# A change to a kernel

A Trainium2 kernel in Tile for eight cores. Each change is traced through the code before it is run; then its result is given, and at the end why.

## The inputs

From the reference program:

~~~python
D_MODEL = 1024
BATCH = 1
SEQ = 1024
DEPTH = 2
HEAD_DIM = 64
MIX_WIDTH = 1024
A_HEADS = 4
A_KV_HEADS = 2
B_HEADS = 4
B_QK_DIM = 32
B_V_DIM = 64
C_HEADS = 4
C_Q_LORA = 256
C_KV_LORA = 128
C_NOPE = 64
C_ROPE = 32
C_V_DIM = 64
D_HEADS = 4
DILATED_CONFIGS = ((128, 1), (512, 4), (2048, 16))
D_FF = 2816
GRID_W = 64
Q_BLOCK = 128
ROPE_THETA = 10000.0
NORM_EPS = 1e-6
IN_SPLITS = (
    A_HEADS * HEAD_DIM, A_KV_HEADS * HEAD_DIM, A_KV_HEADS * HEAD_DIM,
    B_HEADS * 2 * B_QK_DIM, B_HEADS * 2 * B_QK_DIM, B_HEADS * B_V_DIM,
    C_Q_LORA, C_KV_LORA, C_ROPE,
    D_HEADS * HEAD_DIM, D_HEADS * HEAD_DIM, D_HEADS * HEAD_DIM,
)
IN_WIDTH = sum(IN_SPLITS)
kernel_name = 'hybrid_parallel_heads_encoder'
_drawn_inputs = setup_float32
def setup_float32(seed: int = 0) -> dict:
    key = jax.random.key(0)
    ks = jax.random.split(key, 26)
    f32 = jnp.float32
    def nrm(k, shape, fan_in):
        return jax.random.normal(k, shape, f32) * fan_in ** -0.5
    def gain(k, n):
        return 1.0 + 0.02 * jax.random.normal(k, (DEPTH, n), f32)
    return {
        'x': jax.random.normal(ks[0], (BATCH, SEQ, D_MODEL), f32),
        'norm1_g': gain(ks[1], D_MODEL),
        'w_in': nrm(ks[2], (DEPTH, D_MODEL, IN_WIDTH), D_MODEL),
        'a_qn_g': gain(ks[3], HEAD_DIM),
        'a_kn_g': gain(ks[4], HEAD_DIM),
        'b_qn_g': gain(ks[5], B_QK_DIM),
        'b_kn_g': gain(ks[6], B_QK_DIM),
        'b_lam_q1': 0.1 * jax.random.normal(ks[7], (DEPTH, B_QK_DIM), f32),
        'b_lam_k1': 0.1 * jax.random.normal(ks[8], (DEPTH, B_QK_DIM), f32),
        'b_lam_q2': 0.1 * jax.random.normal(ks[9], (DEPTH, B_QK_DIM), f32),
        'b_lam_k2': 0.1 * jax.random.normal(ks[10], (DEPTH, B_QK_DIM), f32),
        'b_sub_g': gain(ks[11], B_V_DIM),
        'c_qa_g': gain(ks[12], C_Q_LORA),
        'c_kva_g': gain(ks[13], C_KV_LORA),
        'c_wqb': nrm(ks[14], (DEPTH, C_Q_LORA, C_HEADS * (C_NOPE + C_ROPE)), C_Q_LORA),
        'c_wkvb': nrm(ks[15], (DEPTH, C_KV_LORA, C_HEADS * (C_NOPE + C_V_DIM)), C_KV_LORA),
        'c_qn_g': gain(ks[16], C_NOPE + C_ROPE),
        'c_kn_g': gain(ks[17], C_NOPE + C_ROPE),
        'd_qn_g': gain(ks[18], HEAD_DIM),
        'd_kn_g': gain(ks[19], HEAD_DIM),
        'w_out': nrm(ks[20], (DEPTH, MIX_WIDTH, D_MODEL), MIX_WIDTH),
        'norm2_g': gain(ks[21], D_MODEL),
        'w_up': nrm(ks[22], (DEPTH, D_MODEL, 2 * D_FF), D_MODEL),
        'conv_w': nrm(ks[23], (DEPTH, 3, 2 * D_FF), 3),
        'conv_b': 0.02 * jax.random.normal(ks[24], (DEPTH, 2 * D_FF), f32),
        'w_down': nrm(ks[25], (DEPTH, D_FF, D_MODEL), D_FF),
    }
def setup_float32(seed=0):
    import zlib
    import numpy as np
    out = dict(_drawn_inputs(seed))
    spreads = {}
    factors = {'norm1_g': 2.96,
     'a_qn_g': 8.0,
     'a_kn_g': 8.0,
     'b_qn_g': 5.798,
     'b_kn_g': 5.506,
     'b_lam_k1': 2.882,
     'b_lam_q2': 5.293,
     'b_lam_k2': 8.0,
     'b_sub_g': 4.718,
     'c_qa_g': 8.0,
     'c_kva_g': 8.0,
     'c_qn_g': 8.0,
     'c_kn_g': 8.0,
     'd_qn_g': 8.0,
     'd_kn_g': 8.0,
     'norm2_g': 2.705,
     'conv_b': 2.761}
    for name, (base, spread) in spreads.items():
        noise = np.random.default_rng([zlib.crc32(name.encode()), seed]).standard_normal(out[name].shape)
        drawn = base * np.exp(spread * noise) if base else spread * noise
        out[name] = jnp.asarray(drawn.astype(out[name].dtype))
    for name, factor in factors.items():
        out[name] = (out[name] * factor).astype(out[name].dtype)
    return out
def setup_inputs():
    return {k: jnp.asarray(v).astype(jnp.bfloat16) for k, v in setup_float32(0).items()}
~~~

## The kernel

This version passes the check below. Parts that the changes do not touch are left out, as marked.

~~~python
import math
from contextlib import ExitStack
import numpy as np
import concourse.bass as bass
from concourse import mybir
F16 = mybir.dt.float16
F32 = mybir.dt.float32
BF = mybir.dt.bfloat16
AF = mybir.ActivationFunctionType
OP = mybir.AluOpType
AX = mybir.AxisListType
P = 128
EPS = 1e-6
GROUPS = [list(range(8))]
RING = 18
MASKED = 30000.0
def input_shard_spec():
    return {"x": (None, ("core_a", "core_b", "hbm"), None)}
def _tables():
    pos = np.arange(1024, dtype=np.float64)
    freq = 1.0 / (10000.0 ** (np.arange(0, 32, 2, dtype=np.float64) / 32))
    def cs(ang):
        c, s = np.cos(ang), np.sin(ang)
        return np.concatenate([c, c], -1), np.concatenate([-s, s], -1)
    cr, sr = cs((pos // 64)[:, None] * freq)
    cc, sc = cs((pos % 64)[:, None] * freq)
    cm, sm = cs(pos[:, None] * freq)
# ... lines 28 to 37 left out
def kernel(tc, ins, outs):
    nc = tc.nc
    with (
        tc.sbuf_pool(name="const", bufs=1) as cp,
        tc.sbuf_pool(name="ring", bufs=RING) as ring,
        tc.sbuf_pool(name="work", bufs=1) as wp,
    ):
        _body(tc, nc, ins, outs[0], cp, ring, wp)
def _body(tc, nc, ins, out, cp, ring, wp):
    V, S, G, T = nc.vector, nc.scalar, nc.gpsimd, nc.tensor
# ... lines 48 to 55 left out
    def big(name="big"):
        return bigpool[0].tile([P, 1024], F32, name=name, tag="big", bufs=2)
    def acc(name="acc"):
        return bigpool[0].tile([P, 512], F32, name=name, tag="sm", bufs=4)
    def small16(name="sm16"):
        return bigpool[0].tile([P, 8, 128], F16, name=name, tag="sm", bufs=4)
    def small32(name="sm32"):
        return bigpool[0].tile([P, 512], F32, name=name, tag="sm", bufs=4)
    def sqt(name="sq"):
        return wp.tile([P, 512], F32, name=name, tag="sq", bufs=2)
    def t2(name="t2"):
        return wp.tile([P, 1024], F16, name=name, tag="t2", bufs=5)
    def tiny(n, name="tiny"):
        return wp.tile([P, n], F32, name=name, tag="tiny%d" % n, bufs=4)
    def wview(name, l, c0, c1, k0, k1):
        return ins[name][l].rearrange("(k p) n -> p k n", p=P)[:, k0:k1, c0:c1]
    def nload(name, l):
        t = wp.tile([P, 1024], BF, name=name, tag="ng", bufs=2)
        nc.sync.dma_start(out=t[:], in_=ins[name][l].partition_broadcast(P))
        return t
    gr = {}
    def bload(name, n, eng=nc.sync):
        t = cp.tile([P, 2, n], BF, name="g_" + name)
        eng.dma_start(out=t[:], in_=ins[name][:, :].partition_broadcast(P))
        gr[name] = t
    PROJ = ([(0, 512)], [(512, 1024)], [(1024, 1280), (2208, 2464)], [(1280, 1696)], [(1696, 2208)])
    PAIRS = (0, 2, 6, 4)
    EARLY = RING - 4
    class Stream:
        def __init__(self):
            self.items, self.order, self.tiles, self.auto = [], [], {}, False
            self.issued, self.nring, self.used_ring, self.pos, self.limit = 0, 0, 0, 0, 0
        def issue(self):
# ... lines 89 to 91 left out
            if spill is None:
                t = ring.tile([P, 2048], BF, name="w", tag="w")
# ... lines 94 to 98 left out
            for o, n, k, src in fn:
                nc.sync.dma_start(out=t[:, o:o + n].rearrange("p (a b) -> p a b", a=k), in_=src)
        def pump(self, n=1000):
            while n > 0 and self.issued < self.limit:
                spill = self.items[self.order[self.issued]][1]
                if spill is None and self.nring - self.used_ring >= RING:
                    return
                self.issue()
                n -= 1
        def get(self):
            if self.pos and self.tiles[self.pos - 1][1]:
                self.used_ring += 1
            if self.auto:
                self.pump()
            while self.pos not in self.tiles:
                self.issue()
            t, _ = self.tiles[self.pos]
            self.pos += 1
            return t
    ws = Stream()
    marks = []
    def plan(l):
        mk = {}
        for cols in PROJ:
            for kh in range(2):
                parts = []
                width = sum(c1 - c0 for c0, c1 in cols)
                o = 0
                for c0, c1 in cols:
                    parts.append((o, 4 * (c1 - c0), 4, wview("w_in", l, c0, c1, 4 * kh, 4 * kh + 4)))
                    o += 4 * (c1 - c0)
                ws.items.append((parts, None))
        mk["in"] = len(ws.items)
        for k2 in PAIRS:
            ws.items.append(([(0, 2048, 2, wview("w_out", l, 0, 1024, k2, k2 + 2))], None))
        mk["out"] = len(ws.items)
        for it in range(11):
            for sd in range(2):
                c0 = 2816 * sd + 256 * it
                ws.items.append(([(0, 2048, 8, wview("w_up", l, c0, c0 + 256, 0, 8))], None))
        mk["up"] = len(ws.items)
        for j in range(11):
            parts = []
            u = 4 * j
            while u < 4 * j + 4:
                q, kk = u // 11, u % 11
                n = min(4 * j + 4 - u, 11 - kk)
                parts.append((512 * (u - 4 * j), 512 * n, 2 * n,
                              wview("w_down", l, 256 * q, 256 * q + 256, 2 * kk, 2 * kk + 2 * n)))
                u += n
            ws.items.append((parts, (lambda j=j: dslot(j)) if j < 10 else None))
        mk["down"] = len(ws.items)
        u0, u1 = mk["out"], mk["up"]
        ws.order += list(range(len(ws.order), u0 + EARLY)) + [u1, u1 + 1, u1 + 2] + list(range(u0 + EARLY, u1))
        mk["mixer"] = len(ws.order)
        ws.order += list(range(u1 + 3, mk["down"]))
        marks.append(mk)
    def dslot(j):
        e, i = [(eA, 0), (eB, 0), (eB, 1), (eCl, 0), (eCl, 1), (eD, 0), (eD, 1), (eC, 0), (eC, 1), (eC, 2)][j]
        return e[:].rearrange("p r f -> p (r f)")[:, 2048 * i:2048 * i + 2048].bitcast(BF)
    plan(0)
    plan(1)
    ws.limit = marks[0]["in"]
    x16 = wp.tile([P, 1024], BF, name="x16", tag="t2", bufs=5)
    nc.sync.dma_start(out=x16[:], in_=ins["x"][0])
    n1g = [None, None]
    n2g = [None, None]
    n1g[0] = nload("norm1_g", 0)
    ident = cp.tile([P, P], F16, name="ident")
    nc.sync.dma_start(out=ident[:], in_=id_d[:, :])
    ws.pump(2)
    bload("a_qn_g", 64)
    bload("a_kn_g", 64)
    rope = cp.tile([P, 192], F32, name="rope")
    nc.sync.dma_start(out=rope[:], in_=rope_d[bass.ds(pid_s, 1)].rearrange("a p n -> (a p) n"))
    ws.pump(1)
    bload("b_qn_g", 32)
    bload("b_kn_g", 32)
    ws.pump(1)
    bload("c_qa_g", 256)
    bload("c_kva_g", 128)
    ws.pump(1)
    bload("d_qn_g", 64)
    bload("d_kn_g", 64)
    ws.pump(1)
    bload("c_qn_g", 96)
    bload("c_kn_g", 96)
    ws.pump(1)
    for nm, n in (("b_lam_q1", 32), ("b_lam_k1", 32), ("b_lam_q2", 32), ("b_lam_k2", 32), ("b_sub_g", 64)):
        bload(nm, n)
    xf = cp.tile([P, 1024], F32, name="xf")
    G.tensor_copy(xf[:], x16[:])
    biasB = cp.tile([P, 1024], F16, name="biasB")
    biasD = cp.tile([P, 4, 1024], F16, name="biasD")
    identb = cp.tile([P, P], BF, name="identb")
    cwraw = cp.tile([88, 4, 128], BF, name="cwraw")
    def late_loads():
        j0 = (7 - pid_s) * 128
        nc.sync.dma_start(out=biasB[:], in_=bias_d[:, 0, bass.ds(j0, 1024)])
        nc.sync.dma_start(out=biasD[:], in_=bias_d[:, 1:5, bass.ds(j0, 1024)])
        nc.sync.dma_start(out=identb[:], in_=idb_d[:, :])
        for l in range(2):
            nc.sync.dma_start(out=cwraw[44 * l:44 * l + 44, 0:3, :], in_=ins["conv_w"][l].rearrange("t (c p) -> c t p", p=P))
            nc.sync.dma_start(out=cwraw[44 * l:44 * l + 44, 3, :], in_=ins["conv_b"][l].rearrange("(c p) -> c p", p=P))
    mA = cp.tile([P, 258], F16, name="mA")
    mB = cp.tile([P, 516], F16, name="mB")
    mC = cp.tile([P, 1284], F16, name="mC")
    mD = cp.tile([P, 516], F16, name="mD")
    eps = cp.tile([P, 1], F32, name="eps")
    V.memset(eps[:], EPS)
    warm = cp.tile([P, 512], F16, name="warm")
    V.memset(warm[:], 0.0)
    for m in (mA, mB, mC, mD):
        G.memset(m[:], 1.0)
    qpA = cp.tile([P, 2, 2, 128], F16, name="qpA")
    qpB = cp.tile([P, 4, 2, 128], F16, name="qpB")
    qpD = cp.tile([P, 2, 2, 128], F16, name="qpD")
    for m in (qpA, qpB, qpD):
        G.memset(m[:], 0.0)
    eA = cp.tile([P, 8, 258], F16, name="eA")
    eB = cp.tile([P, 8, 516], F16, name="eB")
    eC = cp.tile([P, 8, 772], F16, name="eC")
    eCl = cp.tile([P, 8, 512], F16, name="eCl")
    eD = cp.tile([P, 8, 516], F16, name="eD")
    hmine = cp.tile([P, 8, 2], F16, name="hmine")
    halo = cp.tile([P, 10, 16], F16, name="halo")
    G.memset(halo[:], 0.0)
    tabs = [None, None]
    C_a, S_a, C_m, S_m = rope[:, 0:64], rope[:, 64:128], rope[:, 128:160], rope[:, 160:192]
    def make_tables(l):
        d = {}
        TC = cp.tile([P, 6, 64], F32, name="TC%d" % l, tag="TC")
        TS = cp.tile([P, 6, 64], F32, name="TS%d" % l, tag="TS")
        for h0, h1, g, sc in ((0, 4, gr["a_qn_g"], -0.125), (4, 6, gr["a_kn_g"], 1.0)):
            nh = h1 - h0
            gs = cp.tile([P, 64], F32, name="gsA%d_%d" % (l, h0))
            G.tensor_scalar(gs[:], g[:, l, :], sc, None, OP.mult)
            G.tensor_tensor(TC[:, h0:h1, :], gs[:].unsqueeze(1).to_broadcast([P, nh, 64]),
                            C_a.unsqueeze(1).to_broadcast([P, nh, 64]), OP.mult)
            gsv = gs[:].rearrange("p (a x f) -> p a x f", a=2, x=2)
            sv = S_a.rearrange("p (a x f) -> p a x f", a=2, x=2)
            tv = TS[:].rearrange("p h (a x f) -> p h a x f", a=2, x=2)
            for xx in range(2):
                for aa in range(2):
                    G.tensor_tensor(tv[:, h0:h1, aa, xx, :], sv[:, aa, xx, :].unsqueeze(1).to_broadcast([P, nh, 16]),
                                    gsv[:, aa, 1 - xx, :].unsqueeze(1).to_broadcast([P, nh, 16]), OP.mult)
        d["TC"], d["TS"] = TC, TS
        gB = cp.tile([P, 8, 32], F32, name="gB%d" % l)
        gB0 = cp.tile([P, 32], F32, name="gB0%d" % l)
        G.tensor_tensor(gB0[:], gr["b_qn_g"][:, l, :], gr["b_kn_g"][:, l, :], OP.mult)
        for h in range(4):
            G.tensor_scalar(gB[:, 2 * h:2 * h + 2, :], gB0[:].unsqueeze(1).to_broadcast([P, 2, 32]),
                            -(32 ** -0.5) * 2.0 ** (h + 1), None, OP.mult)
        gD = cp.tile([P, 64], F32, name="gD%d" % l)
        G.tensor_tensor(gD[:], gr["d_qn_g"][:, l, :], gr["d_kn_g"][:, l, :], OP.mult)
        G.tensor_scalar(gD[:], gD[:], -0.125, None, OP.mult)
        gC = cp.tile([P, 96], F32, name="gC%d" % l)
        G.tensor_scalar(gC[:], gr["c_qn_g"][:, l, :], -(96 ** -0.5), None, OP.mult)
        gCk = cp.tile([P, 32], F32, name="gCk%d" % l)
        G.tensor_copy(gCk[:], gr["c_kn_g"][:, l, 64:96])
        for nm, gg in (("q", gC[:, 64:96]), ("k", gCk[:])):
            a = cp.tile([P, 32], F32, name="mC%s%d" % (nm, l))
            b = cp.tile([P, 32], F32, name="mS%s%d" % (nm, l))
            G.tensor_tensor(a[:], gg, C_m, OP.mult)
            G.tensor_tensor(b[:, 0:16], gg[:, 16:32], S_m[:, 0:16], OP.mult)
            G.tensor_tensor(b[:, 16:32], gg[:, 0:16], S_m[:, 16:32], OP.mult)
            d["mC" + nm], d["mS" + nm] = a, b
        gCn = cp.tile([P, 64], F32, name="gCn%d" % l)
        G.tensor_tensor(gCn[:], gC[:, 0:64], gr["c_kn_g"][:, l, 0:64], OP.mult)
        li = 0.8 - 0.6 * math.exp(-0.3 * l)
        gsub = cp.tile([P, 64], F32, name="gsub%d" % l)
        G.tensor_scalar(gsub[:], gr["b_sub_g"][:, l, :], 1.0 - li, None, OP.mult)
        lam2 = cp.tile([P, 2, 32], F32, name="lam2%d" % l)
        G.tensor_tensor(lam2[:, 0, :], gr["b_lam_q1"][:, l, :], gr["b_lam_k1"][:, l, :], OP.mult)
        G.tensor_tensor(lam2[:, 1, :], gr["b_lam_q2"][:, l, :], gr["b_lam_k2"][:, l, :], OP.mult)
        d.update(gB=gB, gD=gD, gCn=gCn, gsub=gsub, lam2=lam2, li=li)
        tabs[l] = d
    def lam_tables(l):
        if True:
            d = tabs[l]
            ls = cp.tile([P, 2], F32, name="ls%d" % l)
            V.reduce_sum(out=ls[:], in_=d["lam2"][:], axis=AX.X)
            S.activation(ls[:], ls[:], AF.Exp)
            lv = cp.tile([P, 2], F32, name="lv%d" % l)
            V.memset(lv[:], 1.0)
            V.scalar_tensor_tensor(lv[:, 1:2], ls[:, 1:2], -d["li"], ls[:, 0:1], OP.add, OP.subtract)
            d["lamv"] = lv
    cw = cp.tile([P, 4, 88], F32, name="cw")
    def conv_tables():
        ps = bigpool[0].tile([P, 4, 128], BF, name="cwT", tag="sm", bufs=4)
        for t in range(4):
            T.transpose(ps[:, t, 0:88], cwraw[:, t, :], identb[0:88, 0:88])
        V.tensor_copy(cw[:], ps[:, :, 0:88])
    I32 = mybir.dt.int32
    def rstd_of(ss, n, dim, name):
        def w(nm):
            return wp.tile([P, n], F32, name=name + nm, tag="rs%s%d" % (nm, n), bufs=3)
# ... lines 296 to 303 left out
    def pool_rstd(ss, n, dim, name):
        def w(nm):
            return wp.tile([P, n], F32, name=name + nm, tag="rs%s%d" % (nm, n), bufs=3)
        u, y, a_ = w("u"), w("y"), w("a")
        V.tensor_scalar(u[:], ss, 1.0 / dim, EPS, OP.mult, OP.add)
        V.tensor_scalar(y[:].bitcast(I32), u[:].bitcast(I32), -0.5, float(0x5F1FFFF9), OP.mult, OP.add)
        for c1, c2 in ((0.703952253 * 2.38924456, 0.703952253), (1.5, 0.5)):
            G.tensor_tensor(a_[:], y[:], y[:], OP.mult)
            G.tensor_tensor(a_[:], a_[:], u[:], OP.mult)
            G.tensor_scalar(a_[:], a_[:], -c2, c1, OP.mult, OP.add)
            G.tensor_tensor(y[:], a_[:], y[:], OP.mult)
        return y
    def act_rstd(ss, n, dim, name):
        u = wp.tile([P, n], F32, name=name + "s", tag="rs_s%d" % n, bufs=3)
        S.activation(u[:], ss, AF.Sqrt, bias=eps[:], scale=1.0 / dim)
        V.reciprocal(u[:], u[:])
        return u
    def act_table(func, after=None):
        t = tiny(1, "tab")
        S.activation(t[:], eps[:] if after is None else after, func, bias=eps[:], scale=0.0)
    def keep_warm(n):
        ps = acc("warm")
        for _ in range(n):
            T.matmul(ps[:], lhsT=warm[:, 0:128], rhs=warm[:], start=True, stop=True)
    def row_rstd(l):
        s1 = tiny(1, "s1")
        if l == 0:
            ss = tiny(2, "ss")
            sq = sqt("sqx")
            S.activation(sq[:], x16[:, 0:512], AF.Square, accum_out=ss[:, 0:1])
            sq = sqt("sqx")
            V.tensor_tensor_reduce(out=sq[:], in0=x16[:, 512:1024], in1=x16[:, 512:1024], scale=1.0, scalar=0.0, op0=OP.mult,
                                   op1=OP.add, accum_out=ss[:, 1:2])
            V.tensor_tensor(s1[:], ss[:, 0:1], ss[:, 1:2], OP.add)
        else:
            V.reduce_sum(out=s1[:], in_=ss4[0][:], axis=AX.X)
        return act_rstd(s1[:], 1, 1024, "rx")
    def transposes(dst_ps, src16, n, width=128):
        for i in range(n):
            T.transpose(dst_ps[0:width, i, :], src16[:, i * width:(i + 1) * width], ident[:])
    def norm1(l, lp):
        src = x16 if l == 0 else xf
        if l:
            keep_warm(12)
        else:
            act_table(AF.Sqrt)
        r = row_rstd(l)
        hts = [wp.tile([P, 8, 130], F16, name="hT%d" % i, tag="hT%d" % i, bufs=1) for i in range(2 - l)]
        hs = [t2("h_%d" % i) for i in range(2 - l)]
        h32 = []
        for hf in range(2):
            c = slice(512 * hf, 512 * hf + 512)
            if l == 0:
                h32.append(lp.tile([P, 512], F32, name="h32", tag="pp", bufs=3))
                V.scalar_tensor_tensor(h32[hf][:], src[:, c], r[:], n1g[l][:, c], OP.mult, OP.mult)
                S.activation(hs[0][:, c], h32[hf][:], AF.Copy)
            else:
                V.scalar_tensor_tensor(hs[0][:, c], src[:, c], r[:], n1g[l][:, c], OP.mult, OP.mult)
        for hf in range(2):
            c = slice(512 * hf, 512 * hf + 512)
            if l == 0:
                V.tensor_tensor(hs[1][:, c], h32[hf][:], hs[0][:, c], OP.subtract)
        for hf in range(2):
            for i in range(2 - l):
                ps = small16()
                for j in range(4):
                    T.transpose(ps[:, j, :], hs[i][:, (4 * hf + j) * 128:(4 * hf + j + 1) * 128], ident[:])
                if i or (l and hf):
                    V.tensor_copy(hts[i][:, 4 * hf:4 * hf + 4, 0:128], ps[:, 0:4, :])
                else:
                    S.activation(hts[i][:, 4 * hf:4 * hf + 4, 0:128], ps[:, 0:4, :], AF.Copy)
        return hts
    def hilo(src, n, l, name):
        hi = t2(name + "hi")
        S.activation(hi[:, 0:n], src, AF.Copy)
        if l:
            return [hi]
        lo = t2(name + "lo")
        G.tensor_tensor(lo[:, 0:n], src, hi[:, 0:n], OP.subtract)
        return [hi, lo]
    def qT_tile(n, name):
        return wp.tile([P, n, 128], F16, name=name, tag=name, bufs=1)
    ET = mybir.EngineType
    def layer(l):
        if l == 0:
            make_tables(0)
        d = tabs[l]
        ctx = ExitStack()
        pctx = ExitStack()
        lp = pctx.enter_context(tc.sbuf_pool(name="mixer", bufs=1, reuse_waits="tile"))
        bigpool[0] = pctx.enter_context(tc.psum_pool(name="bigp", bufs=1, reuse_waits="tile"))
        with tc.manual_schedule(engines={ET.PE, ET.DVE, ET.Activation, ET.SP}):
            mixer(l, d, lp)
        pctx.close()
        ffn(l, ctx)
        ctx.close()
    def mixer(l, d, lp):
        hT = norm1(l, lp)
        sends = [eA, eB, eD, eC] + ([eCl] if l == 0 else [])
        cctx = ExitStack()
        cc = cctx.enter_context(tc.collective(replica_groups=GROUPS, shared_outs=[e[:] for e in sends], sems=len(sends)))
        incs = {}
        def send(i, m):
            incs[i] = cc.remote_dma_broadcast_einops(sends[i][:], m, remote_sem=cc.sems[i], repeat="R p f -> S p R f")
        def recv(i):
            cc.wait_inc(cc.sems[i], incs[i], acquire=[sends[i][:]])
        def proj(ps, cols, parts):
            w2 = [ws.get(), ws.get()]
            n = len(parts) * 8
            wo, po = 0, 0
            left = 4
            for c0, c1 in cols:
                m = c1 - c0
                i = 0
                for k in range(8):
                    for h_ in parts:
                        T.matmul(ps[:, po:po + m], lhsT=h_[:, k, 0:128],
                                 rhs=w2[k // 4][:, wo + (k % 4) * m:wo + (k % 4 + 1) * m], start=i == 0, stop=i == n - 1)
                        i += 1
                        left -= 1
                        if left == 0:
                            left = 4
                            yield
                wo += 4 * m
                po += m
        def run(g):
            for _ in g:
                pass
        ws.auto = False
        ws.pump()
        pA = acc("pA")
        run(proj(pA, PROJ[0], hT))
        qkv = pA[:, 0:384].rearrange("p (h d) -> p h d", h=6)
        sqA = sqt("sqA")
        S.activation(sqA[:, 0:384], pA[:, 0:384], AF.Square)
        t1 = lp.tile([P, 6, 64], F32, name="t1", tag="f0", bufs=1)
        r2 = lp.tile([P, 6, 64], F32, name="r2", tag="f1", bufs=1)
        ssA = tiny(6, "ssA")
        V.tensor_tensor(t1[:], qkv, d["TC"][:], OP.mult)
        V.reduce_sum(out=ssA[:], in_=sqA[:, 0:384].rearrange("p (h d) -> p h d", h=6), axis=AX.X)
        uA = wp.tile([P, 6], F32, name="uA", tag="uA", bufs=2)
        S.activation(uA[:], ssA[:], AF.Sqrt, bias=eps[:], scale=1.0 / 64)
        pv = pA[:, 0:384].rearrange("p (h x f) -> p h x f", x=2, f=16)
        tv = d["TS"][:].rearrange("p h (a x f) -> p (h a) x f", a=2, x=2)
        rv = r2[:].rearrange("p h (a x f) -> p (h a) x f", a=2, x=2)
        for xx in range(2):
            V.tensor_tensor(rv[:, :, xx, :], pv[:, :, 1 - xx, :], tv[:, :, xx, :], OP.mult)
        V.reciprocal(uA[:], uA[:])
        V.tensor_tensor(t1[:], t1[:], r2[:], OP.add)
        S.activation(mA[:, 128:258].rearrange("p (h e) -> p h e", h=2)[:, :, 0:64],
                     pA[:, 384:512].rearrange("p (h d) -> p h d", h=2), AF.Copy)
        qk = t2("qkA")
        V.tensor_tensor(qk[:, 0:256].rearrange("p (g v d) -> p v g d", g=2, v=2),
                        t1[:, 0:4, :].rearrange("p (v g) d -> p v g d", v=2),
                        uA[:, 0:4].rearrange("p (v g) -> p v g", v=2).unsqueeze(3).to_broadcast([P, 2, 2, 64]), OP.mult)
        V.tensor_tensor(qk[:, 256:384].rearrange("p (h d) -> p h d", h=2), t1[:, 4:6, :],
                        uA[:, 4:6].unsqueeze(2).to_broadcast([P, 2, 64]), OP.mult)
        pB = acc("pB")
        run(proj(pB, PROJ[1], hT))
        ps = small16()
        for i in (2, 0, 1):
            T.transpose(ps[:, i, :], qk[:, i * 128:(i + 1) * 128], ident[:])
        S.activation(mA[:, 0:128], ps[:, 2, :], AF.Copy)
        send(0, mA[:, :])
        for v in range(2):
            V.tensor_copy(qpA[64 * v:64 * v + 64, v, :, :], ps[64 * v:64 * v + 64, 0:2, :])
        def qk_norm(ps_, nh, dh, nm, late):
            sq_ = sqt("sq" + nm)
            S.activation(sq_[:], ps_[:], AF.Square)
            ss_ = tiny(2 * nh, "ss" + nm)
            V.reduce_sum(out=ss_[:], in_=sq_[:].rearrange("p (h d) -> p h d", d=dh), axis=AX.X)
            r_ = (pool_rstd if late else act_rstd)(ss_[:], 2 * nh, dh, "r" + nm)
            return r_
        def qk_scale(ps_, r_, nh, dh, gq, nm, late):
            n_ = lp.tile([P, 256], F32, name="n" + nm, tag="f2", bufs=1)
            pv_ = ps_[:].rearrange("p (h d) -> p h d", d=dh)
            o16 = t2("qk" + nm)
            V.tensor_tensor(o16[:, 256:512].rearrange("p (h d) -> p h d", d=dh), pv_[:, nh:, :],
                            r_[:, nh:].unsqueeze(2).to_broadcast([P, nh, dh]), OP.mult)
            V.tensor_tensor(n_[:].rearrange("p (h d) -> p h d", d=dh), pv_[:, 0:nh, :],
                            r_[:, 0:nh].unsqueeze(2).to_broadcast([P, nh, dh]), OP.mult)
            (G if late else V).tensor_tensor(o16[:, 0:256].rearrange("p (h d) -> p h d", d=dh),
                                             n_[:].rearrange("p (h d) -> p h d", d=dh), gq, OP.mult)
            return o16
        def qk_T1(o16, ps2):
            for i in (2, 3, 0, 1):
                T.transpose(ps2[:, i, :], o16[:, i * 128:(i + 1) * 128], ident[:])
            return ps2
        def qk_T2(ps2, m):
            S.activation(m[:, 0:256].rearrange("p (a b) -> p a b", a=2), ps2[:, 2:4, :], AF.Copy)
        def qk_T3(ps2, dh, qp):
            for v in range(P // dh):
                V.tensor_copy(qp[dh * v:dh * v + dh, v, :, :], ps2[dh * v:dh * v + dh, 0:2, :])
        rB_ = qk_norm(pB, 8, 32, "B", False)
        act_table(AF.Exp)
        qkB = qk_scale(pB, rB_, 8, 32, d["gB"][:], "B", False)
        pV = acc("pV")
        run(proj(pV, PROJ[2], [hT[0]]))
        S.activation(mB[:, 256:516].rearrange("p (h e) -> p h e", h=4)[:, :, 0:64],
                     pV[:, 0:256].rearrange("p (h d) -> p h d", h=4), AF.Copy)
        S.activation(mD[:, 256:516].rearrange("p (h e) -> p h e", h=4)[:, :, 0:64],
                     pV[:, 256:512].rearrange("p (h d) -> p h d", h=4), AF.Copy)
        pC = acc("pC")
        run(proj(pC, PROJ[3], hT))
        psB = qk_T1(qkB, small16())
        qk_T2(psB, mB)
        send(1, mB[:, :])
        recv(0)
        def c_lat():
            st["ssc"] = ssc = tiny(4, "ssc")
            sq = sqt("sqc")
            for i, (a, b, sc) in enumerate(((0, 256, 1 / 16), (256, 384, 128 ** -0.5), (384, 416, 1.0))):
                S.activation(sq[:, a:b], pC[:, a:b], AF.Square, scale=sc, accum_out=ssc[:, i:i + 1])
            st["rl"] = pool_rstd(ssc[:, 0:2], 2, 1, "rl")
        cl = lp.tile([P, 416], F32, name="cl", tag="f3", bufs=1)
        def c_cl():
            rl = st["rl"]
            V.scalar_tensor_tensor(cl[:, 0:256], pC[:, 0:256], rl[:, 0:1], gr["c_qa_g"][:, l, :], OP.mult, OP.mult)
            V.scalar_tensor_tensor(cl[:, 256:384], pC[:, 256:384], rl[:, 1:2], gr["c_kva_g"][:, l, :], OP.mult, OP.mult)
            S.activation(cl[:, 384:416], pC[:, 384:416], AF.Copy)
            st["clp"] = hilo(cl[:, 0:384], 384, l, "cl")
        if l == 0:
            lam_tables(0)
        cwq = cp.tile([P, 2, 384], BF, name="cwq", tag="cwq")
        nc.sync.dma_start(out=cwq[:], in_=ins["c_wqb"][l].rearrange("(k p) n -> p k n", p=P))
        cwkv = cp.tile([P, 512], BF, name="cwkv", tag="cwkv")
        nc.sync.dma_start(out=cwkv[:], in_=ins["c_wkvb"][l])
        if l == 0:
            late_loads()
        st = {}
        st["pD"] = acc("pD")
        gD = proj(st["pD"], PROJ[4], hT)
        n2g[l] = nload("norm2_g", l)
        ws.limit = marks[l]["mixer"]
        def gate(m, n):
            nc.sync.keepalive_nop([nc.sync.lower_ap(m)])
            ws.pump(n)
        def pull(n):
            def f():
                for _ in range(n):
                    next(gD, None)
            return f
        def acc16(name):
            return acc(name)[:].bitcast(F16).rearrange("p (a b) -> p a b", a=8)
        def c_T():
            st["ps"] = acc16("clTp")
            for i, c_ in enumerate(st["clp"]):
                for j in range(3):
                    T.transpose(st["ps"][:, 3 * i + j, :], c_[:, j * 128:(j + 1) * 128], ident[:])
        def c_Tc():
            st["clT"] = []
            for i in range(2 - l):
                t = qT_tile(3, "clT%d" % i)
                S.copy(t[:], st["ps"][:, 3 * i:3 * i + 3, :])
                st["clT"].append(t)
        def c_q():
            st["pQ"] = acc("pQ")
            clT = st["clT"]
            i = 0
            for k in range(2):
                for t in clT:
                    T.matmul(st["pQ"][:, 0:384], lhsT=t[:, k, :], rhs=cwq[:, k, :], start=i == 0, stop=i == 2 * len(clT) - 1)
                    i += 1
        def c_kv():
            st["pK"] = acc("pK")
            clT = st["clT"]
            for i, t in enumerate(clT):
                T.matmul(st["pK"][:], lhsT=t[:, 2, :], rhs=cwkv[:], start=i == 0, stop=i == len(clT) - 1)
        def d_norm():
            st["rD"] = qk_norm(st["pD"], 4, 64, "D", True)
        def d_scale():
            st["qkD"] = qk_scale(st["pD"], st["rD"], 4, 64, d["gD"][:].unsqueeze(1).to_broadcast([P, 4, 64]), "D", True)
        def d_T():
            st["ps"] = qk_T1(st["qkD"], acc16("dTp"))
        def d_Tc():
            qk_T2(st["ps"], mD)
            send(2, mD[:, :])
            qk_T3(st["ps"], 64, qpD)
        def c_stat():
# ... lines 583 to 591 left out
            rot = lp.tile([P, 2, 32], F32, name="rot", tag="rot", bufs=1)
# ... lines 593 to 597 left out
        def c_k():
            kvv = st["pK"][:].rearrange("p (h e) -> p h e", h=4)
            r8 = st["r8"]
            kn = lp.tile([P, 4, 96], F32, name="kn", tag="f0", bufs=1)
# ... lines 602 to 605 left out
            qn = lp.tile([P, 4, 96], F32, name="qn", tag="f1", bufs=1)
# ... lines 607 to 610 left out
            qf = lp.tile([P, 4, 96], F32, name="qf", tag="f2", bufs=1)
            qr = lp.tile([P, 4, 32], F32, name="qr", tag="qr", bufs=1)
            G.tensor_tensor(qf[:, :, 0:64], qn[:, :, 0:64], d["gCn"][:].unsqueeze(1).to_broadcast([P, 4, 64]), OP.mult)
# ... lines 614 to 618 left out
            st["qf"] = qf
        def c_kT():
            st["ps"] = acc16("kTp")
            for i, kp in enumerate(st["kparts"]):
                for h in range(4):
                    T.transpose(st["ps"][0:96, 4 * i + h, :], kp[:, h * 96:h * 96 + 96], ident[:])
        def c_kTc():
            for i in range(2 - l):
                off = 772 * i
# ... lines 628 to 630 left out
            if l == 0:
                send(4, mC[:, 772:1284])
        def c_qs():
            st["qparts"] = hilo(st["qf"][:].rearrange("p h e -> p (h e)"), 384, l, "qC")
        qTC = [qT_tile(4, "qTC%d" % i) for i in range(2 - l)]
        def c_qT():
            st["ps"] = acc16("qTp")
            for i, qp in enumerate(st["qparts"]):
                for h in range(4):
                    T.transpose(st["ps"][0:96, 4 * i + h, :], qp[:, h * 96:h * 96 + 96], ident[:])
        def c_qTc():
            for i in range(2 - l):
                V.tensor_copy(qTC[i][0:96], st["ps"][0:96, 4 * i:4 * i + 4, :])
        mix = wp.tile([P, 1024], F16, name="mix", tag="mix", bufs=1)
        obf = wp.tile([P, 4, 64], F32, name="obf", tag="obf", bufs=1)
        def kview(e, n, c0):
            return lambda hf: e[0:n, 4 * hf:4 * hf + 4, c0:c0 + 128]
        def scaled(dst, o, rec, act):
            if act:
                S.activation(dst, o[:, 0:64], AF.Copy, scale=rec[:])
            else:
                V.tensor_scalar(dst, o[:, 0:64], rec[:], None, OP.mult)
        def put(dst):
            return lambda o, rec, act: scaled(dst, o, rec, act)
        def putB(h, s2):
            def f(o, rec, act):
                if s2 == 0:
                    scaled(obf[:, h, :], o, rec, act)
                else:
                    tb = wp.tile([P, 64], F32, name="tb", tag="tb", bufs=2)
# ... lines 661 to 688 left out
        tiles = tA + tB + tD + tC
        NT = len(tiles)
        def e_S(u):
            u["s"] = big("S")
            n = len(u["terms"])
            for hf in range(2):
                for ti, (lh, rf) in enumerate(u["terms"]):
                    T.matmul(u["s"][:, hf * 512:hf * 512 + 512].rearrange("p (r k) -> p r k", r=4), lhsT=lh, rhs=rf(hf),
                             start=ti == 0, stop=ti == n - 1)
# ... lines 698 to 705 left out
        def e_E(u):
            u["p"] = lp.tile([P, 1024], F16, name="p", tag="pp", bufs=3)
            S.activation(u["p"][:], u["s"][:], AF.Exp, bias=u["ng"][:], scale=-1.0)
        def e_X(u):
            u["o"] = small32("pto")
            u["ptv"] = u["o"][:].bitcast(F16).rearrange("p (k q) -> p k q", k=8)
            for i in range(8):
                T.transpose(u["ptv"][:, i, :], u["p"][:, i * 128:(i + 1) * 128], ident[:])
        def e_C(u, act):
            u["pt"] = lp.tile([P, 8, 128], F16, name="pT", tag="pT", bufs=3)
            if act:
                S.activation(u["pt"][:], u["ptv"], AF.Copy)
            else:
                V.tensor_copy(u["pt"][:], u["ptv"])
        def e_PV(u):
            for j in range(8):
                T.matmul(u["o"][:, 0:65], lhsT=u["pt"][:, j, :], rhs=u["ev"][:, j, u["vo"]:u["vo"] + 65],
                         start=j == 0, stop=j == 7)
# ... lines 724 to 732 left out
        mixT = wp.tile([P, 8, 128], F16, name="mixT", tag="t2", bufs=5)
        def mix_T(ii):
            ps = big("mixTp")[:].bitcast(F16).rearrange("p (x a b) -> p x a b", x=2, a=8)
            for n_, i in enumerate(ii):
                x_ = 1 if len(ii) > 1 and n_ == len(ii) - 1 else 0
                for j in range(2):
                    k = PAIRS[i] + j
                    T.transpose(ps[:, x_, 2 * (0 if x_ else n_) + j, :], mix[:, k * 128:(k + 1) * 128], ident[:])
            for n_, i in enumerate(ii):
                x_ = 1 if len(ii) > 1 and n_ == len(ii) - 1 else 0
                k = PAIRS[i]
                (S.copy if x_ else V.tensor_copy)(mixT[:, k:k + 2, :], ps[:, x_, 2 * (0 if x_ else n_):2 * (0 if x_ else n_) + 2, :])
        def out_mm(i):
            if i == 0:
                st["bo"] = [acc("pO%d" % hf) for hf in range(2)]
            w = ws.get()
            for hf in range(2):
                for j in range(2):
                    T.matmul(st["bo"][hf][:], lhsT=mixT[:, PAIRS[i] + j, :],
                             rhs=w[:, 1024 * j + 512 * hf:1024 * j + 512 * hf + 512],
                             start=i == 0 and j == 0, stop=i == 3 and j == 1)
        bg = {}
        def at(t, *fs):
            bg.setdefault(t, []).extend(fs)
        pe = {}
        def pe_at(t, *fs):
            pe.setdefault(t, []).extend(fs)
        if l == 0:
            ws.pump(1)
        at(-2, c_lat)
        pe_at(-1, pull(2 - l))
        at(-1, lambda: qk_T3(psB, 32, qpB))
        pe_at(0, pull(2 - l))
        at(0, c_cl)
        at(1, d_norm)
        pe_at(2, c_T)
        at(2, c_Tc)
        at(3, d_scale)
        pe_at(5, d_T)
        at(5, d_Tc)
        pe_at(6, c_q, c_kv)
        at(6, c_stat)
        at(8, c_k)
        at(9, c_qs)
        pe_at(10, c_kT)
        at(10, c_kTc)
        pe_at(11, c_qT)
        at(11, c_qTc)
        if l == 0:
            at(13, conv_tables)
        at(-2, lambda: gate(mA[:, :], 2))
        at(-1, lambda: gate(mB[:, :], 2))
        at(14, subnorm)
        def tile_at(t):
            return tiles[t] if 0 <= t < NT else None
        waits = {2: [1], 9: [2], 13: [3, 4] if l == 0 else [3]}
        for t in range(-2, NT + 2):
            for i in waits.get(t, []):
                recv(i)
            if t == 9 and l == 0:
                make_tables(1)
            if t == 12 and l == 0:
                lam_tables(1)
            if tile_at(t):
                e_E(tiles[t])
            if tile_at(t + 1):
                e_R(tiles[t + 1])
            for f in pe.get(t, []):
                f()
            if tile_at(t - 1):
                e_X(tiles[t - 1])
            act_c = t % 2 == 0 and t < NT - 1
            if tile_at(t - 2):
                e_PV(tiles[t - 2])
                rec = tiny(1, "rec")
                V.reciprocal(rec[:], tiles[t - 2]["o"][:, 64:65])
            if t >= NT and tile_at(t - 2):
                tiles[t - 2]["fin"](tiles[t - 2]["o"], rec, False)
            if tile_at(t - 1) and not act_c:
                e_C(tiles[t - 1], False)
            if t < NT and tile_at(t - 2):
                tiles[t - 2]["fin"](tiles[t - 2]["o"], rec, not act_c)
            if tile_at(t - 1) and act_c:
                e_C(tiles[t - 1], True)
            if tile_at(t + 2):
                e_S(tiles[t + 2])
            if tile_at(t - 2) and tiles[t - 2]["reg"] is not None:
                gate(tiles[t - 2]["reg"], 2 if tiles[t - 2]["ev"] is eB else 1)
            if t == NT:
                act_table(AF.Sqrt)
                mix_T([0, 1, 2])
                keep_warm(3)
            if t == NT + 1:
                out_mm(0)
                out_mm(1)
            for f in bg.get(t, []):
                f()
        cctx.close()
        mix_T([3])
        out_mm(2)
        out_mm(3)
        keep_warm(8)
        ss = tiny(2, "ss")
        for hf in range(2):
# ... lines 837 to 841 left out
        for hf in range(2):
            c = slice(512 * hf, 512 * hf + 512)
            xg.append(lp.tile([P, 512], F32, name="xg", tag="pp", bufs=3))
# ... lines 845 to 848 left out
        rs = wp.tile([P, 1], F32, name="rs2", tag="rs2", bufs=2)
# ... lines 850 to 854 left out
        h2T = wp.tile([P, 8, 130], F16, name="h2T", tag="hT1", bufs=1)
# ... lines 856 to 869 left out
        ws.limit = marks[l + 1]["in"] if l == 0 else len(ws.items)
        ws.auto = True
        nc.sync.keepalive_nop([nc.sync.lower_ap(hmine[:])])
        with tc.collective(replica_groups=GROUPS, shared_outs=[halo[:, 1:9, :]], sems=1) as c2:
            inc = c2.remote_dma_broadcast_einops(halo[:, 1:9, :], hmine[:].rearrange("p k e -> p (k e)"),
# ... lines 875 to 884 left out
    def ffn(l, ctx):
        h2T = h2Ts[0]
        fp = ctx.enter_context(tc.sbuf_pool(name="ffn", bufs=1, reuse_waits="tile"))
        fpp = ctx.enter_context(tc.psum_pool(name="ffnp", bufs=1, reuse_waits="tile"))
        gT = fp.tile([P, 22, 128], F16, name="gT", tag="gT", bufs=1)
        for it in range(11):
            u16 = fp.tile([P, 4, 128], F16, name="u16", tag="u16", bufs=3)
            for side in range(2):
                w = ws.get().rearrange("p (k c) -> p k c", k=8)
                pu = fpp.tile([P, 512], F32, name="pU", tag="pU", bufs=8)
                for c in range(2):
                    reg = pu[:, 130 * c:130 * c + 130]
                    for k in range(8):
                        T.matmul(reg, lhsT=w[:, k, 128 * c:128 * c + 128], rhs=h2T[:, k, :], start=k == 0, stop=k == 7)
                ts_ = []
                for c in range(2):
                    reg = pu[:, 130 * c:130 * c + 130]
                    ch = 44 * l + 22 * side + 2 * it + c
                    t = fp.tile([P, 128], F32, name="ct", tag="ct", bufs=10)
                    ts_.append(t)
                    S.activation(t[:], reg[:, 1:129], AF.Identity, bias=cw[:, 3, ch:ch + 1], scale=cw[:, 1, ch:ch + 1])
                for c, t in enumerate(ts_):
                    reg = pu[:, 130 * c:130 * c + 130]
                    ch = 44 * l + 22 * side + 2 * it + c
                    V.scalar_tensor_tensor(t[:], reg[:, 0:128], cw[:, 0, ch:ch + 1], t[:], OP.mult, OP.add)
                    V.scalar_tensor_tensor(u16[:, 2 * side + c, :], reg[:, 2:130], cw[:, 2, ch:ch + 1], t[:], OP.mult, OP.add)
            sg = fp.tile([P, 2, 128], F16, name="sg", tag="sg", bufs=2)
# ... lines 912 to 916 left out
        y = wp.tile([P, 1024], BF, name="y", tag="t2", bufs=5)
        if l:
            evs = [ring.tile([P, 2048], BF, name="w", tag="w")[:].rearrange("p (r f) -> p r f", r=8) for _ in range(4)]
            cc = yctx.enter_context(tc.collective(replica_groups=GROUPS, shared_outs=evs, sems=4))
        incs = []
        def gathered(q):
            cc.wait_inc(cc.sems[q], incs[q], acquire=[evs[q]])
            nc.sync.dma_start(out=out[0].rearrange("(r p) n -> p r n", p=P)[:, :, 256 * q:256 * q + 256], in_=evs[q])
# ... lines 925 to 927 left out
        for u in range(44):
# ... lines 929 to 931 left out
            if kk == 0:
                bd = fpp.tile([P, 512], F32, name="pDn%d" % q, tag="pU", bufs=8)
# ... lines 934 to 957 left out
~~~

## The check

Each version is built for the chip and then run in the instruction-level simulator with its race detector on. The run must end, and the outputs must be finite and agree with the reference within bounds. A version can fail by a data race, a semaphore race, a deadlock, NaN or inf, wrong values, a read of memory that it has not written, or a refusal by the build. The simulator fills memory that was never written with NaN and refuses most reads of bytes that still belong to an earlier tile. Tile gives a tile its slot at its first write; tiles of one tag take their slots in the order in which the code first writes them, while other ready work may be reordered; a deadlock over slots is found when the kernel is built. The race detector takes semaphore waits and drains, with what follows from them, as order. Queue order serves between TensorE's matmuls and transposes, except in the row-tile case below; on another engine it does not order a compute instruction's write after an earlier compute instruction's read, whatever the distance. It also counts as data races, when nothing orders them, two engines on one PSUM bank and 32-partition quadrant, reads included; two matmuls from different row tiles of one tiling mode into one bank and quadrant; and two Pool instructions in which different Q7 cores both read or both write the same 16 partitions, the cores being counted from each operand's start partition. A wait on an engine's compute instruction covers its earlier compute instructions. Most reads of SBUF or PSUM bytes last written under another tensor's name are refused, padding included.

## Change 1, to the kernel above

~~~diff
--- before.py
+++ after.py
@@ -158,7 +158,7 @@
         return e[:].rearrange("p r f -> p (r f)")[:, 2048 * i:2048 * i + 2048].bitcast(BF)
     plan(0)
     plan(1)
-    ws.limit = marks[0]["in"]
+    ws.limit = marks[0]["in"] - 2
     x16 = wp.tile([P, 1024], BF, name="x16", tag="t2", bufs=5)
     nc.sync.dma_start(out=x16[:], in_=ins["x"][0])
     n1g = [None, None]
@@ -166,7 +166,7 @@
     n1g[0] = nload("norm1_g", 0)
     ident = cp.tile([P, P], F16, name="ident")
     nc.sync.dma_start(out=ident[:], in_=id_d[:, :])
-    ws.pump(2)
+    ws.pump(1)
     bload("a_qn_g", 64)
     bload("a_kn_g", 64)
     rope = cp.tile([P, 192], F32, name="rope")
@@ -174,18 +174,11 @@
     ws.pump(1)
     bload("b_qn_g", 32)
     bload("b_kn_g", 32)
-    ws.pump(1)
+    ws.pump(6)
     bload("c_qa_g", 256)
     bload("c_kva_g", 128)
-    ws.pump(1)
     bload("d_qn_g", 64)
     bload("d_kn_g", 64)
-    ws.pump(1)
-    bload("c_qn_g", 96)
-    bload("c_kn_g", 96)
-    ws.pump(1)
-    for nm, n in (("b_lam_q1", 32), ("b_lam_k1", 32), ("b_lam_q2", 32), ("b_lam_k2", 32), ("b_sub_g", 64)):
-        bload(nm, n)
     xf = cp.tile([P, 1024], F32, name="xf")
     G.tensor_copy(xf[:], x16[:])
     biasB = cp.tile([P, 1024], F16, name="biasB")
@@ -193,6 +186,10 @@
     identb = cp.tile([P, P], BF, name="identb")
     cwraw = cp.tile([88, 4, 128], BF, name="cwraw")
     def late_loads():
+        bload("c_qn_g", 96)
+        bload("c_kn_g", 96)
+        for nm, n in (("b_lam_q1", 32), ("b_lam_k1", 32), ("b_lam_q2", 32), ("b_lam_k2", 32), ("b_sub_g", 64)):
+            bload(nm, n)
         j0 = (7 - pid_s) * 128
         nc.sync.dma_start(out=biasB[:], in_=bias_d[:, 0, bass.ds(j0, 1024)])
         nc.sync.dma_start(out=biasD[:], in_=bias_d[:, 1:5, bass.ds(j0, 1024)])
@@ -225,30 +222,36 @@
     G.memset(halo[:], 0.0)
     tabs = [None, None]
     C_a, S_a, C_m, S_m = rope[:, 0:64], rope[:, 64:128], rope[:, 128:160], rope[:, 160:192]
-    def make_tables(l):
+    def make_tablesA(l, E):
         d = {}
         TC = cp.tile([P, 6, 64], F32, name="TC%d" % l, tag="TC")
         TS = cp.tile([P, 6, 64], F32, name="TS%d" % l, tag="TS")
         for h0, h1, g, sc in ((0, 4, gr["a_qn_g"], -0.125), (4, 6, gr["a_kn_g"], 1.0)):
             nh = h1 - h0
             gs = cp.tile([P, 64], F32, name="gsA%d_%d" % (l, h0))
-            G.tensor_scalar(gs[:], g[:, l, :], sc, None, OP.mult)
-            G.tensor_tensor(TC[:, h0:h1, :], gs[:].unsqueeze(1).to_broadcast([P, nh, 64]),
+            E.tensor_scalar(gs[:], g[:, l, :], sc, None, OP.mult)
+            E.tensor_tensor(TC[:, h0:h1, :], gs[:].unsqueeze(1).to_broadcast([P, nh, 64]),
                             C_a.unsqueeze(1).to_broadcast([P, nh, 64]), OP.mult)
             gsv = gs[:].rearrange("p (a x f) -> p a x f", a=2, x=2)
             sv = S_a.rearrange("p (a x f) -> p a x f", a=2, x=2)
             tv = TS[:].rearrange("p h (a x f) -> p h a x f", a=2, x=2)
             for xx in range(2):
                 for aa in range(2):
-                    G.tensor_tensor(tv[:, h0:h1, aa, xx, :], sv[:, aa, xx, :].unsqueeze(1).to_broadcast([P, nh, 16]),
+                    E.tensor_tensor(tv[:, h0:h1, aa, xx, :], sv[:, aa, xx, :].unsqueeze(1).to_broadcast([P, nh, 16]),
                                     gsv[:, aa, 1 - xx, :].unsqueeze(1).to_broadcast([P, nh, 16]), OP.mult)
         d["TC"], d["TS"] = TC, TS
+        tabs[l] = d
+    def make_tablesB(l):
+        d = tabs[l]
         gB = cp.tile([P, 8, 32], F32, name="gB%d" % l)
         gB0 = cp.tile([P, 32], F32, name="gB0%d" % l)
         G.tensor_tensor(gB0[:], gr["b_qn_g"][:, l, :], gr["b_kn_g"][:, l, :], OP.mult)
         for h in range(4):
             G.tensor_scalar(gB[:, 2 * h:2 * h + 2, :], gB0[:].unsqueeze(1).to_broadcast([P, 2, 32]),
                             -(32 ** -0.5) * 2.0 ** (h + 1), None, OP.mult)
+        d["gB"] = gB
+    def make_tablesC(l):
+        d = tabs[l]
         gD = cp.tile([P, 64], F32, name="gD%d" % l)
         G.tensor_tensor(gD[:], gr["d_qn_g"][:, l, :], gr["d_kn_g"][:, l, :], OP.mult)
         G.tensor_scalar(gD[:], gD[:], -0.125, None, OP.mult)
@@ -271,8 +274,7 @@
         lam2 = cp.tile([P, 2, 32], F32, name="lam2%d" % l)
         G.tensor_tensor(lam2[:, 0, :], gr["b_lam_q1"][:, l, :], gr["b_lam_k1"][:, l, :], OP.mult)
         G.tensor_tensor(lam2[:, 1, :], gr["b_lam_q2"][:, l, :], gr["b_lam_k2"][:, l, :], OP.mult)
-        d.update(gB=gB, gD=gD, gCn=gCn, gsub=gsub, lam2=lam2, li=li)
-        tabs[l] = d
+        d.update(gD=gD, gCn=gCn, gsub=gsub, lam2=lam2, li=li)
     def lam_tables(l):
         if True:
             d = tabs[l]
@@ -346,6 +348,7 @@
         if l:
             keep_warm(12)
         else:
+            keep_warm(14)
             act_table(AF.Sqrt)
         r = row_rstd(l)
         hts = [wp.tile([P, 8, 130], F16, name="hT%d" % i, tag="hT%d" % i, bufs=1) for i in range(2 - l)]
@@ -385,20 +388,21 @@
         return wp.tile([P, n, 128], F16, name=name, tag=name, bufs=1)
     ET = mybir.EngineType
     def layer(l):
-        if l == 0:
-            make_tables(0)
-        d = tabs[l]
         ctx = ExitStack()
         pctx = ExitStack()
         lp = pctx.enter_context(tc.sbuf_pool(name="mixer", bufs=1, reuse_waits="tile"))
         bigpool[0] = pctx.enter_context(tc.psum_pool(name="bigp", bufs=1, reuse_waits="tile"))
         with tc.manual_schedule(engines={ET.PE, ET.DVE, ET.Activation, ET.SP}):
-            mixer(l, d, lp)
+            mixer(l, lp)
         pctx.close()
         ffn(l, ctx)
         ctx.close()
-    def mixer(l, d, lp):
+    def mixer(l, lp):
         hT = norm1(l, lp)
+        if l == 0:
+            make_tablesA(0, V)
+            make_tablesB(0)
+        d = tabs[l]
         sends = [eA, eB, eD, eC] + ([eCl] if l == 0 else [])
         cctx = ExitStack()
         cc = cctx.enter_context(tc.collective(replica_groups=GROUPS, shared_outs=[e[:] for e in sends], sems=len(sends)))
@@ -430,7 +434,8 @@
             for _ in g:
                 pass
         ws.auto = False
-        ws.pump()
+        if l:
+            ws.pump()
         pA = acc("pA")
         run(proj(pA, PROJ[0], hT))
         qkv = pA[:, 0:384].rearrange("p (h d) -> p h d", h=6)
@@ -465,6 +470,10 @@
             T.transpose(ps[:, i, :], qk[:, i * 128:(i + 1) * 128], ident[:])
         S.activation(mA[:, 0:128], ps[:, 2, :], AF.Copy)
         send(0, mA[:, :])
+        if l == 0:
+            nc.sync.keepalive_nop([nc.sync.lower_ap(mA[:, :])])
+            ws.limit = marks[0]["in"]
+            ws.pump()
         for v in range(2):
             V.tensor_copy(qpA[64 * v:64 * v + 64, v, :, :], ps[64 * v:64 * v + 64, 0:2, :])
         def qk_norm(ps_, nh, dh, nm, late):
@@ -503,13 +512,13 @@
                      pV[:, 0:256].rearrange("p (h d) -> p h d", h=4), AF.Copy)
         S.activation(mD[:, 256:516].rearrange("p (h e) -> p h e", h=4)[:, :, 0:64],
                      pV[:, 256:512].rearrange("p (h d) -> p h d", h=4), AF.Copy)
-        pC = acc("pC")
-        run(proj(pC, PROJ[3], hT))
         psB = qk_T1(qkB, small16())
         qk_T2(psB, mB)
         send(1, mB[:, :])
         recv(0)
         def c_lat():
+            st["pC"] = pC = acc("pC")
+            run(proj(pC, PROJ[3], hT))
             st["ssc"] = ssc = tiny(4, "ssc")
             sq = sqt("sqc")
             for i, (a, b, sc) in enumerate(((0, 256, 1 / 16), (256, 384, 128 ** -0.5), (384, 416, 1.0))):
@@ -517,22 +526,23 @@
             st["rl"] = pool_rstd(ssc[:, 0:2], 2, 1, "rl")
         cl = lp.tile([P, 416], F32, name="cl", tag="f3", bufs=1)
         def c_cl():
-            rl = st["rl"]
+            rl, pC = st["rl"], st["pC"]
             V.scalar_tensor_tensor(cl[:, 0:256], pC[:, 0:256], rl[:, 0:1], gr["c_qa_g"][:, l, :], OP.mult, OP.mult)
             V.scalar_tensor_tensor(cl[:, 256:384], pC[:, 256:384], rl[:, 1:2], gr["c_kva_g"][:, l, :], OP.mult, OP.mult)
             S.activation(cl[:, 384:416], pC[:, 384:416], AF.Copy)
             st["clp"] = hilo(cl[:, 0:384], 384, l, "cl")
-        if l == 0:
-            lam_tables(0)
         cwq = cp.tile([P, 2, 384], BF, name="cwq", tag="cwq")
         nc.sync.dma_start(out=cwq[:], in_=ins["c_wqb"][l].rearrange("(k p) n -> p k n", p=P))
         cwkv = cp.tile([P, 512], BF, name="cwkv", tag="cwkv")
         nc.sync.dma_start(out=cwkv[:], in_=ins["c_wkvb"][l])
         if l == 0:
             late_loads()
+            make_tablesC(0)
         st = {}
-        st["pD"] = acc("pD")
-        gD = proj(st["pD"], PROJ[4], hT)
+        def projD():
+            st["pD"] = acc("pD")
+            yield from proj(st["pD"], PROJ[4], hT)
+        gD = projD()
         n2g[l] = nload("norm2_g", l)
         ws.limit = marks[l]["mixer"]
         def gate(m, n):
@@ -759,25 +769,26 @@
             pe.setdefault(t, []).extend(fs)
         if l == 0:
             ws.pump(1)
-        at(-2, c_lat)
-        pe_at(-1, pull(2 - l))
+        at(-1, c_lat)
         at(-1, lambda: qk_T3(psB, 32, qpB))
         pe_at(0, pull(2 - l))
-        at(0, c_cl)
+        pe_at(1, pull(2 - l))
+        at(1, c_cl)
         at(1, d_norm)
-        pe_at(2, c_T)
-        at(2, c_Tc)
+        pe_at(3, c_T)
+        at(3, c_Tc)
         at(3, d_scale)
-        pe_at(5, d_T)
-        at(5, d_Tc)
-        pe_at(6, c_q, c_kv)
-        at(6, c_stat)
-        at(8, c_k)
-        at(9, c_qs)
-        pe_at(10, c_kT)
-        at(10, c_kTc)
-        pe_at(11, c_qT)
-        at(11, c_qTc)
+        at(3, lambda: lam_tables(l))
+        pe_at(4, c_q, c_kv)
+        at(4, c_stat)
+        pe_at(7, d_T)
+        at(7, d_Tc)
+        at(6, c_k)
+        at(7, c_qs)
+        pe_at(8, c_kT)
+        at(8, c_kTc)
+        pe_at(9, c_qT)
+        at(9, c_qTc)
         if l == 0:
             at(13, conv_tables)
         at(-2, lambda: gate(mA[:, :], 2))
@@ -789,10 +800,6 @@
         for t in range(-2, NT + 2):
             for i in waits.get(t, []):
                 recv(i)
-            if t == 9 and l == 0:
-                make_tables(1)
-            if t == 12 and l == 0:
-                lam_tables(1)
             if tile_at(t):
                 e_E(tiles[t])
             if tile_at(t + 1):
@@ -817,7 +824,7 @@
             if tile_at(t + 2):
                 e_S(tiles[t + 2])
             if tile_at(t - 2) and tiles[t - 2]["reg"] is not None:
-                gate(tiles[t - 2]["reg"], 2 if tiles[t - 2]["ev"] is eB else 1)
+                gate(tiles[t - 2]["reg"], {6: 0, 10: 3}.get(t - 2, 2) if tiles[t - 2]["ev"] is eB else 1)
             if t == NT:
                 act_table(AF.Sqrt)
                 mix_T([0, 1, 2])
@@ -887,6 +894,10 @@
         fp = ctx.enter_context(tc.sbuf_pool(name="ffn", bufs=1, reuse_waits="tile"))
         fpp = ctx.enter_context(tc.psum_pool(name="ffnp", bufs=1, reuse_waits="tile"))
         gT = fp.tile([P, 22, 128], F16, name="gT", tag="gT", bufs=1)
+        if l == 0:
+            make_tablesA(1, G)
+            make_tablesB(1)
+            make_tablesC(1)
         for it in range(11):
             u16 = fp.tile([P, 4, 128], F16, name="u16", tag="u16", bufs=3)
             for side in range(2):
~~~

### Trace

1. Hunks in order.
 - `ws.limit` becomes 8; the pumps become 1, 1, 6, so slots 0..7 of tag "w" are filled.
 - The `c_qn_g`, `c_kn_g`, `b_lam_*` and `b_sub_g` loads move into `late_loads`.
 - `make_tables` splits into A (engine argument), B and C; `tabs[l]` is set in A.
 - `keep_warm(14)` is added at l == 0, one more tile of PSUM tag "sm".
 - A and B run after `norm1`, A on VectorE; `d` is read after them.
 - Only l == 1 pumps at the top. After `send(0)`, layer 0 issues a nop on `mA`, a limit of 10 and a pump.
 - `pC` and its projection move into `c_lat` (t=-1); `pD` moves into generator `projD`.
 - `make_tablesC(0)` follows `late_loads`.
 - The `at`/`pe_at` times change; `lam_tables(l)` goes to t=3.
 - The layer 1 tables move to the layer 0 `ffn`.
 - The gate counts for B tiles change.

2. Weight stream, layer 0. `marks[0]["in"]` is 10. The pumps issue items 0..7. PROJ[0] gets 0,1; PROJ[1] gets 2,3; both come before `send(0)`. Then `ws.limit = marks[0]["in"]; ws.pump()` issues 8 and 9. PROJ[2] gets 4,5. `c_lat` gets 6,7 at t=-1. `projD` gets 8,9 at its first `next`, in `pe[0]`, after the background work of t=-1. The order of `get` is therefore still 0..9, and each tile holds the weights of its projection.

3. Can the SP nop on `mA` hang? It waits for ScalarE's copies into `mA`. Those need items 0..1, `x16`, `norm1_g`, `ident`, `rope`, the a gains and the transposed `qk`. Every one of these loads stands ahead of the nop on SP, and items 2,3 for `pB` (which PE runs before the transposes) are in the first eight. Nothing upstream needs items 8,9 or a late load, so no cycle forms.

4. Names and gains. Python fills `gr` at each `bload`. A reads `a_*`, B reads `b_qn_g` and `b_kn_g`, both loaded early. C reads the late ones, and `make_tablesC(0)` directly follows `late_loads()`. `d` is bound after A, and C updates the same dictionary. `lam2` exists before t=3. `c_lat` refers to `st`, which is assigned before the call. `lamv` is written at t=3; the first B tile is index 4 if A has four tiles, so its `fin` falls at t=6. The lines of `putB` are partly left out; nothing printed reads `lamv` earlier.

5. VectorE in A: bf16 gain times a constant into fp32, then fp32 tensor products with broadcast views, all SBUF and starting at partition 0. The Trainium skill's hang rule for two SBUF inputs in different quadrants does not apply. The consumers `V.tensor_tensor(t1...)` follow in order, and Tile puts in the dependency waits.

6. Is `TC`, with one slot, overwritten while live? `TC1` is first written in the layer 0 `ffn`; the readers of `TC0` are the `t1` and `rv` products early in mixer 0. The slot is released only after them. The other layer 1 tiles, apart from `TS1`, which shares tag "TS" with `TS0` as `TC1` shares "TC", carry new names, and they existed in the old code too.

7. PSUM tag "sm", four banks, PE in code order. The start gives warm, four transposes, pA, pB, ps, pV, psB. At pC only psB need be live: pV was evacuated by ScalarE and pB by `qk_scale`. `qk_T3(psB)` comes after `c_lat` at t=-1; its wait for pC's statistics does not come back on itself, because pC takes an older slot.

8. First trips. t=0: pD. t=1: pto0; background `c_cl` frees pC. t=2: pto1; `fin(0)` frees pto0. t=3: clTp takes pC's bank, pto2 takes pto0's; live are pD, pto1, clTp, pto2, exactly four. In that trip `fin(1)` frees pto1, `c_Tc` frees clTp and `d_scale` frees pD. t=4: pQ, pK and pto3 need three banks beside pto2, and three are free. All these freeing instructions precede them in code order, so the build can place them.

9. Middle trips. t=5: pto4 takes the bank of pto2, freed by `fin(2)` at t=4. t=6: pto5 takes pto3's. t=7: dTp comes before pto6; `fin(4)` at t=6 gave one bank, and `c_k` at t=6 should give pQ or pK. `c_k` and `c_stat` are partly left out, so the last reads of these are not all visible; `kvv` and `qn` are formed in `c_k`. t=8: kTp and pto7 need two banks, and those of dTp and pto5 are free by then. t=9: qTp follows `c_kTc`. No count above four arises from the printed lines.

10. Can the interleaved pD group be broken? Layer 0 emits 16 matmuls, four per chunk; two chunks at t=0 and two at t=1, while layer 1 has two chunks, one per trip. All are emitted before `d_norm` at background 1. Other `start=True` matmuls go to other tiles, so other banks; the Trainium skill says first_mm clears only its own bank's bits.

11. Shared `st["ps"]`: clTp pe 3 / read 3; dTp 7/7; kTp 8/8; qTp 9/9. No overwriting occurs. `clp` is at 1 for `c_T` at 3, `r8` at 4 for `c_k` at 6, and `qf` at 6 for `c_qs` at 7.

12. Tag "t2", five slots: x16, h0, h1, qkA, qkB, clhi, cllo, qkD, then the k parts and q parts. At background 7 live are qkD (its PE reads were emitted in pe 7), khi, klo, qhi, qlo: five. qlo fits without a later instruction having to free a slot. Tag "f2": nD at 3, then `qf` at 6, with nD's GpSimd read emitted before. That order is unchanged.

13. Collectives. `send(2)` in `d_Tc` is at t=7, `recv(2)` at t=9. `c_kTc` at t=8 holds the visible `send(4)` (the line for 3 is left out), and `recv` of 3 and 4 is at 13. B's `recv(1)` at t=2 keeps its `send(1)` earlier. So each `incs[i]` is set before its use. D scores start at t=10, after `qpD` at 7.

14. Could a gate count of 3 push a spill into `eA` or `eB` too early? The first spill is order 28. After ten gets `used_ring` is 9, so `nring` stops at 27 by `self.nring - self.used_ring >= RING`. Item 27 itself blocks until `out_mm` gets; the spills therefore stay behind. Zero gives an empty loop, and whatever was not issued early is fetched by `get`.

15. Does GpSimd form a cycle? `make_tablesC(0)` waits for late loads that SP issues without waiting on attention results; `c_lat`'s `pool_rstd` may then run after it, and VectorE's `c_cl` waits for that. SP's later gates wait for `mA`, `mB` and tile results, after those loads. The chain ends.

16. `keep_warm(14)` reads `warm`, memset by VectorE before, and its PSUM tile is never read. The fourth transpose tile reuses that bank, PE after PE.

17. Weighing: no fault is established. The riskiest new access is PSUM use at t=4, closed by `d_scale`, `c_Tc` and `fin(1)` at t=3; the residual doubt is the left-out reads of pQ, pK and `lamv`. The forecast is a pass.

Verdict before the run: it passes the check (chance of passing: 82 in 100).

### Result

The version passed the check.

## Why change 1 passed

A near version deadlocked:

~~~text
concourse.bass_interp.DeadlockException: Deadlock detected!
Tile pto_728 (needed by I-729, InstMatmult from kernel.py::723) is waiting for a slot of tag 'sm' of pool 'bigp' (bufs=4); all of that tag's slots are held by dTp_723, pK_662, pQ_657, pto_665.
If the tiles on a line above must be live at the same time, raise bufs= for their tag or give some of them another tag.
Core 0, ins I-730, InstMatmult from kernel.py::723 deadlocked waiting for instruction I-729, InstMatmult from kernel.py::723 to start in instruction I-730
Core 0, ins I-731, InstMatmult from kernel.py::723 deadlocked waiting for instruction I-730, InstMatmult from kernel.py::723 to start in instruction I-731
[cut]
~~~

From that version to this one:

~~~diff
--- before.py
+++ after.py
@@ -782,6 +782,6 @@
         pe_at(4, c_q, c_kv)
         at(4, c_stat)
-        pe_at(5, d_T)
-        at(5, d_Tc)
+        pe_at(7, d_T)
+        at(7, d_Tc)
         at(6, c_k)
         at(7, c_qs)
~~~

The weak place is the four-slot PSUM tag "sm" while `c_q, c_kv` hold pQ and pK. From t=4 `e_X` adds one pto per trip, and `fin(t-2)` is written after `e_X(t-1)`, so two pto tiles overlap. At t=5 pto3, pQ, pK and pto4 fill all four slots, and at t=6 pto4, pQ, pK and pto5 do.

The near version put `pe_at(5, d_T)` there: dTp takes the fourth slot just before `e_X` of tile 4. The message names the holders dTp, pK, pQ and pto_665 (likely pto3) and the waiter pto_728 (likely pto4).

None can leave. pto3 needs its `e_PV`, which PE has behind the blocked matmul. dTp also needs the `qk_T3` copies, written after that trip's `V.reciprocal`, which waits for the same `e_PV`. pK goes no earlier than `c_k` at t=6, which takes its view `kvv`; the last read of pQ is not printed, but the message shows pQ still held.

`pe_at(7, d_T)` and `at(7, d_Tc)` put dTp after `at(6, c_k)`. At t=7 only pto5, dTp and pto6 must be live. The last reads of pQ and pK are left out; the pass shows they end in time.

The rule, from the message and the code: a tile waits for a slot, and a queue in fixed order cannot pass it.

On a chip. No chip run of this version is shown, and a pass in the simulator leaves that open.

The trace in hindsight. The forecast was right. Step 9 decided it: "dTp comes before pto6; `fin(4)` at t=6 gave one bank, and `c_k` at t=6 should give pQ or pK". Recounting t=-1 to t=9 gives at most four live tiles, four at each of t=3 to t=6. One detail of step 6 is wrong, without effect: the `rv` products read `TS0`, and only the `t1` product reads `TC0`. 

Step 17 puts the most risk at t=4; that trip is as full as counted, but the near run shows t=5 as the trip where one more tile deadlocks.

Step 9 rested on the left-out lines of `c_k` and `c_stat`, step 12 on those of `c_k`, step 4 on `putB` and an assumed four A tiles, step 13 on the unseen send of 3. The pass settles these doubts, in the simulator only.

To carry over. When a change moves when PSUM tiles of one tag are first written in a hand-ordered pipeline, count the live tiles trip by trip at each first write, and check that each releasing instruction does not stand behind the blocked one on its queue.
